# A change to a kernel

A Trainium2 kernel in raw Bass. Each change is traced through the code before it is run; then its result is given, and at the end why.

## The inputs

From the reference program:

~~~python
D_MODEL = 1024
BATCH = 1
SEQ = 512
DEPTH = 1
DEC_BATCH = 8
DEC_SEQ = 8
PAST_LEN = 2048
PAGE_SIZE = 128
MIX_W = D_MODEL
ATT_W = MIX_W // 2
SGU_W = MIX_W - ATT_W
N_ATT_HEADS = 8
D_V = ATT_W // N_ATT_HEADS
D_QK = D_V // 2
N_SGU_GROUPS = 8
SGU_GC = SGU_W // N_SGU_GROUPS
CHUNK = 128
IN_W = 3 * ATT_W + 2 * SGU_W
N_EXPERT_GROUPS = 4
EXPERTS_PER_GROUP = 4
N_EXPERTS = N_EXPERT_GROUPS * EXPERTS_PER_GROUP
TOP_K_IN_GROUP = 2
D_EXPERT = D_MODEL // 2
Q_BLOCK = 128
KV_PAGES_PER_STEP = 8
EPS = 1e-6
kernel_name = "hymba_diffattn_sgu_hmoe_step"
F32 = jnp.float32
_drawn_inputs = setup_inputs
def setup_inputs(seed: int = 0) -> dict:
    key = jax.random.key(seed)
    ks = iter(jax.random.split(key, 48))
    def nrm(shape, scale):
        return jax.random.normal(next(ks), shape, F32) * scale
    n_pages = PAST_LEN // PAGE_SIZE
    n_pool = (5 * DEC_BATCH * n_pages) // 4
    page_table = jax.random.permutation(next(ks), n_pool)[:DEC_BATCH * n_pages].reshape(DEC_BATCH, n_pages).astype(jnp.int32)
    L = DEPTH
    return {
        "x_prompt": nrm((BATCH, SEQ, D_MODEL), 1.0),
        "x_sample": nrm((DEC_BATCH, DEC_SEQ, D_MODEL), 1.0),
        "cache_k": nrm((L, n_pool, PAGE_SIZE, N_ATT_HEADS, 2 * D_QK), 1.0),
        "cache_v": nrm((L, n_pool, PAGE_SIZE, N_ATT_HEADS, D_V), 1.0),
        "page_table": page_table,
        "c_prompt": nrm((BATCH, D_MODEL), 1.0),
        "c_sample": nrm((DEC_BATCH, D_MODEL), 1.0),
        "w_ada": nrm((L, D_MODEL, 6 * D_MODEL), 0.5 * D_MODEL ** -0.5),
        "b_ada": nrm((L, 6 * D_MODEL), 0.02),
        "g_pre_mix": 1.0 + nrm((L, D_MODEL), 0.05),
        "g_post_mix": 1.0 + nrm((L, D_MODEL), 0.05),
        "g_pre_ffn": 1.0 + nrm((L, D_MODEL), 0.05),
        "g_post_ffn": 1.0 + nrm((L, D_MODEL), 0.05),
        "w_in": nrm((L, D_MODEL, IN_W), D_MODEL ** -0.5),
        "lam_q1": nrm((L, D_QK), 0.1),
        "lam_k1": nrm((L, D_QK), 0.1),
        "lam_q2": nrm((L, D_QK), 0.1),
        "lam_k2": nrm((L, D_QK), 0.1),
        "g_subln": 1.0 + nrm((L, D_V), 0.05),
        "sgu_ln_g": 1.0 + nrm((L, SGU_W), 0.05),
        "sgu_ln_b": nrm((L, SGU_W), 0.02),
        "sgu_ws": nrm((L, N_SGU_GROUPS, CHUNK, CHUNK), CHUNK ** -0.5),
        "sgu_bs": 1.0 + nrm((L, N_SGU_GROUPS, CHUNK), 0.02),
        "w_out": nrm((L, MIX_W, D_MODEL), MIX_W ** -0.5),
        "w_rg": nrm((L, D_MODEL, N_EXPERT_GROUPS), D_MODEL ** -0.5),
        "b_rg": nrm((L, N_EXPERT_GROUPS), 0.01),
        "w_re": nrm((L, D_MODEL, N_EXPERTS), D_MODEL ** -0.5),
        "b_re": nrm((L, N_EXPERTS), 0.01),
        "w_gate": nrm((L, N_EXPERTS, D_MODEL, D_EXPERT), D_MODEL ** -0.5),
        "w_up": nrm((L, N_EXPERTS, D_MODEL, D_EXPERT), D_MODEL ** -0.5),
        "w_down": nrm((L, N_EXPERTS, D_EXPERT, D_MODEL), D_EXPERT ** -0.5),
    }
def setup_inputs(seed=0):
    import zlib
    import numpy as np
    out = dict(_drawn_inputs(seed))
    spreads = {}
    factors = {'g_post_ffn': 4.085,
     'lam_q1': 3.72,
     'lam_k1': 4.334,
     'lam_q2': 3.919,
     'lam_k2': 3.804,
     'sgu_bs': 4.377,
     'b_re': 7.126}
    for name, (base, spread) in spreads.items():
        noise = np.random.default_rng([zlib.crc32(name.encode()), seed]).standard_normal(out[name].shape)
        drawn = base * np.exp(spread * noise) if base else spread * noise
        out[name] = __import__('jax').numpy.asarray(drawn.astype(out[name].dtype))
    for name, factor in factors.items():
        out[name] = (out[name] * factor).astype(out[name].dtype)
    return out
~~~

## The kernel

This version passes the check below. Parts that the changes do not touch are left out, as marked.

~~~python
import math
from contextlib import ExitStack
import numpy as np
import concourse.bass as bass
from concourse import mybir
ALU = mybir.AluOpType
ACT = mybir.ActivationFunctionType
F32 = mybir.dt.float32
I32 = mybir.dt.int32
AX = mybir.AxisListType.X
P = 128
D = 1024
KC = D // P
SEQ = 512
SB, ST, NS = 8, 8, 64
TOK = SEQ + NS
NT = 5
PAST, PAGE, NPAGE, NPOOL = 2048, 128, 16, 160
ROWKEYS = 8
PAGEROWS = PAGE // ROWKEYS
H, DV, DQK = 8, 64, 32
HP = H // 2
# ... lines 23 to 27 left out
UNIT = 4096
# ... lines 29 to 36 left out
def constant_table():
# ... lines 38 to 68 left out
    at, parts = {}, []
# ... lines 70 to 72 left out
        at[name] = (n, a.shape[1])
        n += a.shape[1]
        parts.append(a)
    past = -slope * (PAST + t - np.arange(PAST).reshape(2, P, ROWKEYS).transpose(0, 2, 1).reshape(1, PAST))
    return at, np.ascontiguousarray(np.concatenate(parts, 1).astype(np.float32)), \
        np.ascontiguousarray(past.astype(np.float32))
class Layout:
    RING, X, HT, MP = 0, 6 * UNIT, 6 * UNIT + 5120, 6 * UNIT + 9728
    QKT, V, MIX, CST = MP + 4096, MP + 8704, MP + 11264, MP + 16384
# ... lines 82 to 86 left out
        self.qT = self.at(self.QKT, HP * TOK).rearrange("p (h t) -> p h t", h=HP)
        self.kT = self.at(self.QKT + HP * TOK, HP * TOK).rearrange("p (h t) -> p h t", h=HP)
        self.v = self.at(self.V, NT * 512).rearrange("p (t n) -> p t n", t=NT)
        self.mix = self.at(self.MIX, NT * D).rearrange("p (t n) -> p t n", t=NT)
        self.n_small = 0
    def at(self, off, n, p0=0, p1=P):
        return self.sb[p0:p1, off:off + n]
    def cst(self, name, p1=P):
        off, n = self.where[name]
        return self.at(self.CST + off, n, 0, p1)
# ... lines 97 to 100 left out
def chain(eng, sem, start=0):
    count = [start]
    def link(ins):
        count[0] += 1
        ins.then_inc(sem, 1)
        eng.wait_ge(sem, count[0])
    link.count = count
    return link
ADA = [[0, 1, 2, 3], [3, 4, 5, 0], [3, 4, 5, 0]]
WIN = [4, 5, 0, 1, 2]
WIN_ORDER = ["s", "u", "v", "k", "q"]
WIN_COL = {"q": 0, "k": 1, "v": 2, "u": 3, "s": 4}
# ... lines 113 to 118 stand in the diff
         [("ada", r, j, s) for r in (1, 2) for j, s in enumerate(ADA[r])]
def fills(kind, r, j):
    n = STATIC.index(next(u for u in STATIC if u[:3] == (kind, r, j)))
    return sum(u[3] == STATIC[n][3] for u in STATIC[:n + 1])
STATIC_USES = [sum(u[3] == s for u in STATIC) for s in range(6)]
class Program:
# ... lines 125 to 128 left out
        self.PS = ctx.enter_context(nc.psum_tensor("ps", [P, 8, 512], F32))
        self.L = Layout(sb, self.PS, where, ncst)
        L = self.L
# ... lines 132 to 143 left out
        self.mod = nc.dram_tensor("mod_rows", (NS + 1, 6 * D), F32).ap()
# ... lines 145 to 152 left out
        self.lam = L.at(L.take(136), 136)
        self.w_r = L.at(L.take(160), 160).rearrange("p (k n) -> p k n", k=KC)
        self.gsub = L.at(L.take(DV), DV)
        self.stats = L.at(L.take(48), 48)
# ... lines 157 to 159 left out
        self.weights = self.lam[:, 100:110].rearrange("p (t j) -> p t j", t=NT)
        self.x1 = L.at(L.X, NT * D).rearrange("p (t n) -> p t n", t=NT)
    def sem(self, name):
        self.passing.append(self.nc.alloc_semaphore(name=name))
        return self.passing[-1]
    def stand_apart(self, eng):
        eng.sem_inc(self.apart, 1)
# ... lines 167 to 172 left out
    def condition(self, block):
        nc, a, L, PS = self.nc, self.a, self.L, self.PS
# ... lines 175 to 180 left out
        dchain, pchain = self.sem("dve_chain_a"), self.sem("pool_chain_a")
# ... lines 182 to 197 left out
        def evac(eng, t, half, done):
            n = rows(t)
            eng.wait_ge(tr_done, t + 1)
            src = PS[:, 6 + half, :].rearrange("p (k t) -> p k t", k=4)[:, :, 0:n]
            dst = L.hT[:, 4 * half:4 * half + 4, t * P:t * P + n]
            if half == 0:
                eng.activation(dst, src, ACT.Copy).then_inc(done, 1)
            else:
                eng.tensor_copy(dst, src).then_inc(done, 1)
# ... lines 207 to 333 left out
    def load_unit(self, sp, unit):
# ... lines 335 to 337 left out
        dst = self.L.ring[slot].rearrange("p (k n) -> p k n", k=KC)
# ... lines 339 to 368 left out
    def project(self, block):
        nc, a, o, L, PS = self.nc, self.a, self.o, self.L, self.PS
        grp_done, evac_done, post_done, post_ev = (self.sem(n) for n in ("grp_done", "evac_done", "post_done",
                                                                         "post_evac"))
        bn_done, rs_done, vs_ready, u_done, k_out, v_out, vs_out, ln_in = (
            self.sem(n) for n in ("bn_done", "rs_done", "vs_ready", "u_done", "k_out", "v_out", "vs_out", "ln_in"))
        dchain, pchain = self.sem("dve_chain_b"), self.sem("pool_chain_b")
        lam_in, lam_sum, lam_exp = (self.sem(n) for n in ("lam_in", "lam_sum", "lam_exp"))
        self.grp_done, self.evac_done, self.post_ev, self.posts = grp_done, evac_done, post_ev, 3 * NT
        summed = self.sem("summed")
        half = L.mix[0:NS, 3, 0:512]
        lam = self.lam
        self.dist_bias = L.at(L.MP, 4096).rearrange("p (h n) -> p h n", h=H)
# ... lines 382 to 431 left out
        def _(act):
            for n, (c, t) in enumerate(groups):
# ... lines 434 to 459 left out
                else:
                    act.activation(E[n % 4][0:r], src, ACT.Copy,
                                   scale=DQK ** -0.5 if c == "q" else 1.0).then_inc(evac_done, 1)
# ... lines 463 to 469 left out
        def _(dve):
            link = chain(dve, dchain)
            def post(m):
# ... lines 473 to 478 left out
                if c == "s":
                    bias = self.bsT if t < 4 else self.bs8
# ... lines 481 to 483 left out
                else:
                    dst = L.kT if c == "k" else L.qT
                    dve.tensor_copy(dst[:, :, t * P:t * P + r],
                                    bank.rearrange("p (h t) -> p h t", h=HP)[:, :, 0:r]).then_inc(post_ev, 1)
# ... lines 488 to 493 left out
            for n, (c, t) in enumerate(groups):
                r = rows(t)
                e = E[n % 4][0:r]
                if t == 4:
                    dve.wait_ge(grp_done, n + 1)
                    link(dve.tensor_copy(half, PS[NS:P, n % 4, :]))
                    dve.tensor_tensor(PS[0:NS, n % 4, :], PS[0:NS, n % 4, :], half, ALU.add).then_inc(summed, 1)
                if c == "s":
                    dve.wait_ge(evac_done, n + 1)
                    link(dve.bn_stats(self.stats[0:r, 0:6], e))
                    dve.bn_aggr(mv[0:r], self.stats[0:r, 0:6]).then_inc(bn_done, 1)
                    dve.wait_ge(rs_done, t + 1)
# ... lines 506 to 508 left out
                elif c == "u":
# ... lines 510 to 513 left out
                    dve.tensor_tensor(L.mix[0:r, t, 512:], e, L.mix[0:r, t, 512:], ALU.mult).then_inc(u_done, 1)
# ... lines 515 to 535 left out
        def _(pe):
# ... lines 537 to 559 left out
            for n, (c, t) in enumerate(groups):
# ... lines 561 to 576 left out
                else:
                    for k in range(KC // 2):
                        for c0, kk in ((0, k), (NS, k + KC // 2)):
                            last = pe.matmul(PS[c0:c0 + NS, n % 4, :], L.hT[:, kk, SEQ:TOK], w[:, kk, :],
                                             start=k == 0, stop=k == KC // 2 - 1)
                last.then_inc(grp_done, 1)
# ... lines 583 to 589 left out
    def load_pages(self, pool, cache, b, half, slot, k):
        index = self.ints[:, 80 + slot:81 + slot]
        pool.tensor_copy(index, self.ints[:, bass.ds(64 + 2 * b + half, 1)]).then_inc(self.staged, 1)
        pool.wait_ge(self.staged, k + 1)
# ... lines 594 to 603 stand in the diff
                                 self.gsub[0:r].unsqueeze(1).to_broadcast([r, H, DV]), ALU.mult)
    def power(self, pool, link, ss, n, r, scale, done):
        link(pool.tensor_scalar(ss[0:r], ss[0:r], scale, EPS, ALU.mult, ALU.add))
# ... lines 607 to 624 stand in the diff
        @block.gpsimd
        def _(pool):
            link = chain(pool, pchain)
            pool.wait_ge(self.ada_done, 3)
            pool.wait_ge(self.grp_done, 5 * NT)
            for k, (cache, b, slots) in enumerate(((self.ck, 0, K_SLOT[0]), (self.ck, 1, K_SLOT[1]),
                                                   (self.cv, 0, V_SLOT))):
                for half in range(2):
                    self.load_pages(pool, cache, b, half, slots[half], 2 * k + half)
# ... lines 634 to 667 stand in the diff
                        act.wait_ge(pv_done, m - 1)
                    act.activation(at[m % 2][:, 0:i + 1, :],
                                   PS[:, 4 + m % 2, 0:P * (i + 1)].rearrange("p (b q) -> p b q", q=P),
                                   ACT.Copy).then_inc(at_done, 1)
        @block.vector
        def _(dve):
            link = chain(dve, dchain)
            dve.wait_ge(self.mod_out, 16 * 3)
# ... lines 676 to 741 stand in the diff
                        pe.wait_ge(o_read, i - 1)
                    for c in COLS:
                        for b in range(i + 1):
                            last = pe.matmul(PS[c:c + 64, 6 + i % 2, DV * h:DV * h + DV],
                                             at[m % 2][:, b, c:c + 64],
                                             L.v[:, b, DV * h:DV * h + DV], start=b == 0, stop=b == i)
                    last.then_inc(pv_done, 1)
# ... lines 749 to 761 stand in the diff
        osb = L.at(n0 + 11456, 256, 0, NS)
# ... lines 763 to 776 stand in the diff
                    step(2 * i + 3, 1, True, True)
                    step(2 * i + 4, 0, True, True)
                step(SB - 1, 1, True, True)
                step(SB, 0, False, True)
            @block.sync
            def _(sp):
                sp.wait_ge(k_tr, 16 * (SB - 1))
# ... lines 784 to 788 left out
            def _(pool):
                def refill(b, par, k, count):
                    if k:
                        for half in range(2):
                            pool.wait_ge(k_tr, 16 * b + 8 * half + 8)
                            self.load_pages(pool, self.ck, b + 2, half, K_SLOT[par][half], count + half)
                    if differs(b, 0):
                        for half in range(2):
                            if half == 0:
                                pool.wait_ge(pv_done, b)
                            if differs(b, SB):
                                self.load_pages(pool, self.cv, b, half, V_SLOT[half], count + (2 if k else 0) + half)
                        pool.wait_ge(o_ready, b)
# ... lines 802 to 807 stand in the diff
                    refill(2 * i + 2, 0, True, 8 * i + 12)
                refill(5, 1, True, 24)
                refill(6, 0, False, 28)
                refill(7, 1, False, 30)
                refill(8, 0, False, 32)
                pool.wait_ge(o_out[0], 16 * 4)
# ... lines 814 to 820 stand in the diff
                        if ch >= 2:
                            act.wait_ge(s_done, 5 * b + ch - 1)
                        elif differs(b, 0):
                            act.wait_ge(s_done, 5 * b - 2 + ch)
                        act.activation(kt[ch % 2][:, h, :], PS[:, h, :], ACT.Copy).then_inc(kt_act, 1)
                def step(b, par, keys, vals):
# ... lines 827 to 831 left out
                    if vals:
                        act.wait_ge(pt_done, 3 * f + 1)
                        if differs(f, 0):
                            act.wait_ge(pv_done, f)
                        act.activation(at[:, 0:8, :], PS[:, 6, :].rearrange("p (g n) -> p g n", g=8),
                                       ACT.Copy).then_inc(at_act, 1)
                    if keys:
                        evac(b, 3)
                    if vals:
                        act.wait_ge(pt_done, 3 * f + 3)
                        act.activation(at[0:NS, 16, :], PS[0:NS, 6, 0:NS], ACT.Copy).then_inc(at_act, 1)
                        act.wait_ge(pv_done, f + 1)
                        act.activation(osb, PS[NS:P, 7, 0:256], ACT.Copy).then_inc(o_hi, 1)
                    if keys:
                        act.wait_ge(m_ready, b + 1)
                        act.activation(S[par], S[par], ACT.Exp, bias=nm[:, par:par + 1],
                                       accum_out=sums[:, par:par + 1]).then_inc(exp_done, 1)
# ... lines 849 to 864 stand in the diff
                        if ch >= 2:
                            dve.wait_ge(s_done, 5 * b + ch - 1)
                        elif differs(b, 0):
                            dve.wait_ge(s_done, 5 * b - 2 + ch)
                        dve.tensor_copy(kt[ch % 2][:, h, :], PS[:, h, :]).then_inc(kt_dve, 1)
                def bias_max(b, ch, par):
                    n = 512 if ch < 4 else NS
                    dve.wait_ge(s_done, 5 * b + ch + 1)
                    self.stand_apart(dve)
                    dve.tensor_tensor_reduce(out=S[par][:, 512 * ch:512 * ch + n],
                                             in0=PS[:, 4 + (par + ch) % 2, 0:n],
# ... lines 876 to 882 stand in the diff
                        if differs(b, 0) and differs(b, 1):
                            dve.wait_ge(s_done, 5 * b - 5)
                        dve.tensor_copy(qst[par], qbd[:, bass.ds(b, 1)].rearrange("p b h g t -> p (b h) (g t)")
                                        ).then_inc(q_st, 1)
                        if differs(b, 0):
                            dve.wait_ge(s_read, 5 * b)
                        dve.tensor_copy(own, L.cst("own")[:, bass.ds(56 - ST * b, NS)]).then_inc(own_st, 1)
                    if vals:
                        dve.wait_ge(exp_done, f + 1)
                        dve.reciprocal(rs[:, 1 - par:2 - par], sums[:, 1 - par:2 - par]).then_inc(rs_done, 1)
                        dve.wait_ge(rs_done, f + 1)
                        if differs(f, 0) and differs(f, 1):
                            dve.wait_ge(pt_done, 3 * (f - 1))
                        dve.tensor_scalar_mul(coef[1 - par], base, rs[:, 1 - par:2 - par]).then_inc(c_ready, 1)
# ... lines 897 to 906 left out
                    if vals:
                        dve.wait_ge(pt_done, 3 * f + 2)
                        if differs(f, 0):
                            dve.wait_ge(pv_done, f)
                        dve.tensor_copy(at[:, 8:16, :], PS[:, 6, :].rearrange("p (g n) -> p g n", g=8)
                                        ).then_inc(at_dve, 1)
                    if keys:
                        bias_max(b, 3, par)
                        dve.wait_ge(own_st, b + 1)
                        bias_max(b, 4, par)
                        dve.wait_ge(s_read, 5 * b + 5)
                        dve.tensor_reduce(nm[:, par:par + 1], mx, AX, ALU.max, negate=True).then_inc(m_ready, 1)
                    if vals:
                        dve.wait_ge(o_hi, f + 1)
                        dve.wait_ge(pv_done, f + 1)
                        dve.tensor_tensor(osum.rearrange("p g d -> p (g d)"), PS[0:NS, 7, 0:256], osb,
                                          ALU.add).then_inc(o_lo, 1)
                        dve.wait_ge(o_lo, f + 1)
                        dve.tensor_tensor(osum, osum, L.cst("diag", NS).unsqueeze(2).to_broadcast([NS, 4, DV]),
                                          ALU.mult).then_inc(o_own, 1)
                        dve.wait_ge(o_own, f + 1)
                        if not isinstance(f, int) or f >= 2:
# ... lines 929 to 935 stand in the diff
                    slot = K_SLOT[par][ch // 2]
                    if ch % 2 == 0:
                        pe.wait_ge(self.pages_full[slot], 16 + 8 * (b - par))
                    kp = L.ring[slot].rearrange("p (g n) -> p g n", g=NPAGE // 2)
                    for h in range(HP):
# ... lines 941 to 943 left out
                        for g in range(4):
                            last = pe.transpose(PS[:, h, P * g:P * g + P], kp[:, 4 * (ch % 2) + g, P * h:P * h + P],
                                                L.cst("ident"))
                        last.then_inc(k_tr, 1)
                def scores(b, ch, par):
# ... lines 949 to 952 left out
                    if ch >= 2 or differs(b, 0):
                        pe.wait_ge(s_read, 5 * b + ch - 1)
                    for h in range(HP):
                        rhs = kt[ch % 2][:, h, :] if ch < 4 else L.kT[:, h, SEQ:TOK]
                        last = pe.matmul(bank[32 * h:32 * h + 32, 0:512 if ch < 4 else NS], qst[par][:, h, :], rhs,
                                         start=True, stop=True)
                    last.then_inc(s_done, 1)
                def weights(f, part, par):
                    if part:
                        pe.wait_ge(at_act if part == 1 else at_dve, 2 * f + 1 if part == 1 else f + 1)
                    else:
                        pe.wait_ge(c_ready, f + 1)
                        if differs(f, 0):
                            pe.wait_ge(at_act, 2 * f)
                    if part < 2:
                        for g in range(8):
                            page = 8 * part + g
                            for c in COLS:
                                last = pe.matmul(PS[c:c + 64, 6, NS * g:NS * g + NS],
                                                 S[par][:, P * page + c:P * page + c + 64], coef[par],
                                                 start=True, stop=True)
                    else:
                        last = pe.matmul(PS[0:NS, 6, 0:NS], S[par][:, PAST:PAST + NS], coef[par], start=True, stop=True)
                    last.then_inc(pt_done, 1)
                def values(f):
                    if differs(f, 0):
                        pe.wait_ge(o_lo, f)
                        pe.wait_ge(o_hi, f)
                    pe.wait_ge(at_act, 2 * f + 2)
                    pe.wait_ge(at_dve, f + 1)
# ... lines 983 to 994 left out
                    last.then_inc(pv_done, 1)
                def step(b, par, keys, vals):
# ... lines 997 to 1026 left out
    def merge(self, block):
        nc, a, L, PS = self.nc, self.a, self.L, self.PS
# ... lines 1029 to 1040 left out
        dchain, pchain = self.sem("dve_chain_e"), self.sem("pool_chain_e")
        mod = [L.at(L.MP + D * i, D) for i in range(6)]
        g_post, g_pre = L.at(L.QKT + 2048, D), L.at(L.QKT + 3072, D)
        sq = L.at(L.QKT + 4096, 512, 0, NS)
        hv = [L.at(L.V + D * i, D) for i in range(2)]
        osb = L.at(L.V + 2048, 512, 0, NS)
# ... lines 1047 to 1049 left out
        ss8, ss1, ss2 = st[:, 16:24], self.ssq, self.rstd
# ... lines 1051 to 1054 left out
        def take(name, n, base=[r0, L.HT + 4096]):
# ... lines 1056 to 1112 left out
        def _(act):
# ... lines 1114 to 1120 left out
            def evac_h2(t):
# ... lines 1122 to 1125 left out
                act.activation(h2T[t % 2][:, 0:4, 0:m],
                               PS[:, 5, :].rearrange("p (k t) -> p k t", k=4)[:, :, 0:m], ACT.Copy).then_inc(h2_ev, 1)
# ... lines 1128 to 1142 left out
            for t in range(NT):
# ... lines 1144 to 1151 left out
                act.activation(hv[t % 2][0:n], proj(t, n), ACT.Square, accum_out=ss1[0:n, t:t + 1]).then_inc(sq1, 1)
# ... lines 1153 to 1157 left out
                act.activation(hv[t % 2][0:n], self.x1[0:n, t, :], ACT.Square,
                               accum_out=ss2[0:n, t:t + 1]).then_inc(sq2, 1)
# ... lines 1160 to 1163 left out
            act.activation(eg, eg, ACT.Exp).then_inc(exp_out, 1)
            act.wait_ge(exp_in, 2)
            act.activation(ee, ee, ACT.Exp).then_inc(exp_out, 1)
# ... lines 1167 to 1171 left out
        def _(dve):
# ... lines 1173 to 1201 left out
            for t in range(NT):
# ... lines 1203 to 1222 left out
                    read_logits(t - 1)
                dve.wait_ge(rs2, t + 1)
                dve.wait_ge(x1_done, t + 1)
                link(dve.scalar_tensor_tensor(h, x1, ss2[0:n, t:t + 1], mod[i + 1][0:n], ALU.mult, ALU.mult))
# ... lines 1227 to 1234 stand in the diff
            read_logits(NT - 1)
            dve.wait_ge(log_read, NT)
            def bc(x, k):
                return x.unsqueeze(2).to_broadcast([P, NT, k])
            def first_max(dst, vals, top):
                link(dve.tensor_tensor(dst, vals, bc(top, 4), ALU.is_equal))
                link(dve.tensor_tensor(dst, dst, L.cst("desc").unsqueeze(1).to_broadcast([P, NT, 4]), ALU.mult))
                link(dve.tensor_reduce(rk, dst, AX, ALU.max))
                link(dve.tensor_tensor(dst, dst, bc(rk, 4), ALU.is_equal))
# ... lines 1244 to 1248 left out
            ogb = og.unsqueeze(3).to_broadcast([P, NT, 4, 4])
# ... lines 1250 to 1294 left out
            dve.tensor_tensor(R, row.unsqueeze(2).to_broadcast([P, 10, P]),
                              L.cst("row").unsqueeze(1).to_broadcast([P, 10, P]), ALU.is_equal).then_inc(picks_done, 1)
            C4 = C.rearrange("p (t j) c -> p t j c", j=2)
            dve.tensor_tensor(C4, C4, L.cst("token").unsqueeze(2).unsqueeze(3).to_broadcast([P, NT, 2, NTILE]),
                              ALU.mult).then_inc(dchain, 1)
            link.count[0] += 1
            dve.wait_ge(dchain, link.count[0])
# ... lines 1302 to 1314 left out
        def _(pe):
            def mix_tr(t):
# ... lines 1317 to 1320 left out
                if t == 4:
                    pe.wait_ge(mix_ready, 1)
# ... lines 1323 to 1389 left out
        L = self.L
# ... lines 1391 to 1396 left out
    def experts(self, block):
        nc, L, PS = self.nc, self.L, self.PS
# ... lines 1399 to 1407 left out
        def looped(eng, step):
            for e in range(3):
                step(e, e % 2, True, True)
            with eng.Fori(0, (MAIN - 4) // 2) as i:
                step(2 * i + 3, 1, True, True)
                step(2 * i + 4, 0, True, True)
            step(MAIN - 1, 1, True, False)
            step(MAIN, 0, False, False)
        @block.sync
        def _(sp):
# ... lines 1418 to 1421 left out
            def step(e, par):
# ... lines 1423 to 1434 left out
        def _(pool):
# ... lines 1436 to 1448 left out
            def step(e, par, here, ahead):
# ... lines 1450 to 1453 left out
        def _(act):
# ... lines 1455 to 1458 left out
            def step(e, par, here, ahead):
# ... lines 1460 to 1476 left out
        def _(dve):
# ... lines 1478 to 1481 left out
            def step(e, par, here, ahead):
# ... lines 1483 to 1497 left out
        def _(pe):
# ... lines 1499 to 1532 left out
            def step(e, par, here, ahead):
# ... lines 1534 to 1548 left out
    def later_tiles(self, block):
        nc, L, PS = self.nc, self.L, self.PS
# ... lines 1551 to 1557 left out
        def looped(eng, tile):
            many = eng.value_load(self.ints[0:1, 48 + OVER:49 + OVER], min_val=0, max_val=OVER)
            with eng.If(many > 0):
                with eng.Fori(0, OVER) as j:
                    with eng.If(many > j):
                        tile(j)
                        eng.wait_ge(y_out, 16 * j + 16)
                        self.stand_apart(eng)
# ... lines 1566 to 1635 left out
    def combine(self, block):
        nc, a, o, L = self.nc, self.a, self.o, self.L
        y_in = [self.sem(f"h_y_in{t}") for t in range(NT)]
        sq, rs, out_done, stored = (self.sem("h_" + n) for n in ("sq", "rs", "out", "stored"))
        dchain, pchain, y_done = self.sem("dve_chain_h"), self.sem("pool_chain_h"), self.sem("h_y")
        yb = [[L.at(D * (2 * t + j), D) for j in range(2)] for t in range(NT)]
        ga, g, scaled = self.ga[0:2], self.ga[2], self.sem("h_scaled")
# ... lines 1643 to 1655 left out
        def _(act):
            def scale(t):
                act.wait_ge(y_in[t], 32)
                act.activation(yb[t][0][0:rows(t)], yb[t][0][0:rows(t)], ACT.Copy,
                               scale=self.weights[0:rows(t), t, 0:1]).then_inc(scaled, 1)
            scale(0)
            for t in range(NT):
# ... lines 1663 to 1666 left out
                act.activation(yb[t][1][0:n], yb[t][0][0:n], ACT.Square,
                               accum_out=self.rstd[0:n, t:t + 1]).then_inc(sq, 1)
        @block.vector
        def _(dve):
# ... lines 1671 to 1674 left out
            def finish(t):
                n = rows(t)
                dve.wait_ge(rs, t + 1)
                y = yb[t][0][0:n]
                link(dve.scalar_tensor_tensor(y, y, self.rstd[0:n, t:t + 1], ga[t // 4][0:n], ALU.mult, ALU.mult))
                dve.tensor_tensor(y, y, self.x1[0:n, t, :], ALU.add).then_inc(out_done, 1)
# ... lines 1681 to 1717 left out
def kernel(**inputs):
# ... lines 1719 to 1721 left out
    _, table, past = constant_table()
# ... lines 1723 to 1730 left out
~~~

## The check

Each version is built for the chip and then run in the instruction-level simulator with its race detector on. The run must end, and the outputs must be finite and agree with the reference within bounds. A version can fail by a data race, a semaphore race, a deadlock, NaN or inf, wrong values, a read of memory that it has not written, or a refusal by the build. The simulator fills memory that was never written with NaN and refuses most reads of bytes that still belong to an earlier tile.

## Change 1, to the kernel above

~~~diff
--- before.py
+++ after.py
@@ -113,6 +113,7 @@
 ADA_AFTER = [("k", 2), ("q", 2)]
 K_SLOT = [[0, 1], [2, 3]]
 V_SLOT = [4, 5]
+DEEP = 5
 W_OUT = [0, 1]
 EXPERT = [[2, 3, 4], [5, 0, 1]]
 STATIC = [("ada", 0, j, s) for j, s in enumerate(ADA[0])] + [("win", 0, c, s) for c, s in enumerate(WIN)] + \
@@ -594,10 +595,11 @@
         self.stand_apart(pool)
         pool.indirect_dma_start(self.L.ring[slot], None, cache,
                                 bass.IndirectOffsetOnAxis(ap=index, axis=0)).then_inc(self.pages_full[slot], 16)
-    def head_norm(self, dve, link, o, sq, ss, dst, r, need, give, k):
-        heads = o.rearrange("p (h d) -> p h d", h=H)
+    def head_squares(self, dve, link, o, sq, ss, r, need):
         link(dve.tensor_tensor(sq, o, o, ALU.mult))
         dve.tensor_reduce(ss[0:r], sq.rearrange("p (h d) -> p h d", h=H), AX, ALU.add).then_inc(need, 1)
+    def head_scale(self, dve, link, o, ss, dst, r, give, k):
+        heads = o.rearrange("p (h d) -> p h d", h=H)
         dve.wait_ge(give, k)
         link(dve.tensor_tensor(heads, heads, ss[0:r].unsqueeze(2).to_broadcast([r, H, DV]), ALU.mult))
         return dve.tensor_tensor(dst.rearrange("p (h d) -> p h d", h=H), heads,
@@ -607,18 +609,23 @@
         pool.tensor_tensor(ss[0:r], ss[0:r], self.L.cst("half", r)[:, 0:n], ALU.pow).then_inc(done, 1)
     def attend_prompt(self, block):
         nc, a, L, PS = self.nc, self.a, self.L, self.PS
-        (s_done, s_read, m_ready, exp_done, a_ready, t_done, at_done, pv_done, o_read, ss_ready, ss_power) = (
-            self.sem("c_" + n) for n in ("scores", "scores_read", "max", "exp", "weights", "transposed", "evacuated",
+        (s_done, s_read, exp_done, a_ready, t_done, at_done, pv_done, o_read, ss_ready, ss_power) = (
+            self.sem("c_" + n) for n in ("scores", "scores_read", "exp", "weights", "transposed", "evacuated",
                                          "pv", "o_read", "ss_ready", "ss_power"))
+        cf_ready = self.sem("c_ratio")
         dchain, pchain, zeroed = self.sem("dve_chain_c"), self.sem("pool_chain_c"), self.sem("c_zeroed")
+        self.past_in, self.qbd_ready = self.sem("c_past_in"), self.sem("c_qbd")
+        self.ss_ready, self.ss_power, self.o_read = ss_ready, ss_power, o_read
+        self.dchain_c, self.pchain_c = dchain, pchain
         n0 = L.X
-        pb = [[L.at(n0 + 4096 + 1024 * i + 512 * j, 512) for j in range(2)] for i in range(3)]
+        pb = [[L.at(n0 + 2048 + 1024 * i + 512 * j, 512) for j in range(2)] for i in range(DEEP)]
         at = [L.at(n0 + 7168 + 512 * i, 512).rearrange("p (b q) -> p b q", b=4) for i in range(2)]
-        osb, sq = L.at(n0 + 8192, 512), L.at(n0 + 8704, 512)
-        ss = self.stats[:, 16:24]
-        mx, nm, sums, cf, r1 = (L.at(n0 + 9216 + 64 * i, 64) for i in range(5))
-        qz = [L.at(n0 + 2048 * i, 2048).rearrange("p (h g q) -> p h g q", h=HP, g=4) for i in range(2)]
-        q_zero = self.sem("c_q_zero")
+        sq = L.at(n0 + 8192, 512)
+        ss = self.ss_c = self.stats[:, 16:24]
+        nm, sums, cf, r1 = (L.at(n0 + 9216 + 64 * i, 64) for i in range(4))
+        self.past = L.at(n0, PAST)
+        self.qbd = L.at(n0 + 12608, SB * P).rearrange("p (b h g t) -> p b h g t", b=SB, h=HP, g=4)
+        self.base = L.at(n0 + 12224, NS)
         lam = self.lam
         work = [(i, h) for i in range(4) for h in range(H)]
         N = len(work)
@@ -634,34 +641,34 @@
             link(pool.memset(L.mix[:, 4, 0:512], 0.0))
             pool.dma_start(self.y_rows[MAIN * P:].rearrange("(p r) (c n) -> p (r c) n", p=P, n=512),
                            L.mix[:, 4:5, 0:512].to_broadcast([P, 2 * OVER, 512])).then_inc(zeroed, 16)
-            for i in range(4):
-                pool.wait_ge(ss_ready, i + 1)
-                self.power(pool, link, ss, H, P, 1.0 / DV, ss_power)
+            for m in range(N):
+                q = 2 * m
+                pool.wait_ge(exp_done, q + 2)
+                pool.tensor_scalar(cf[:, q:q + 1], sums[:, q:q + 1], lam[:, 133:134], sums[:, q + 1:q + 2],
+                                   ALU.mult, ALU.divide).then_inc(cf_ready, 1)
+                if m % H == 6 and m // H >= 1:
+                    pool.wait_ge(ss_ready, m // H)
+                    self.power(pool, link, ss, H, P, 1.0 / DV, ss_power)
+            self.pchain_c_at = link.count[0]
             pool.wait_ge(zeroed, 16)
         @block.scalar
         def _(act):
-            def place_q(i):
-                if i >= 2:
-                    act.wait_ge(s_done, 2 * H * (i - 1))
-                for g in range(4):
-                    act.activation(qz[i % 2][:, :, g, :], L.qT[:, :, P * i:P * i + P], ACT.Copy,
-                                   scale=L.cst("group")[:, g:g + 1]).then_inc(q_zero, 1)
             act.wait_ge(self.post_ev, self.posts)
             act.wait_ge(self.mod_out, 16 * 3)
             act.wait_ge(self.mod_outs, 16 * 12)
-            place_q(0)
-            for n in range(N + 2):
+            act.wait_ge(self.grp_done, 5 * NT)
+            act.dma_start(self.past, a["past_bias"]).then_inc(self.past_in, 16)
+            for n in range(N + 3):
                 if n < N:
-                    act.wait_ge(m_ready, n + 1)
                     w = P * (work[n][0] + 1)
                     for j in range(2):
                         q = 2 * n + j
-                        act.activation(pb[n % 3][j][:, 0:w], pb[n % 3][j][:, 0:w], ACT.Exp, bias=nm[:, q:q + 1],
+                        act.wait_ge(s_read, q + 1)
+                        act.activation(pb[n % DEEP][j][:, 0:w], pb[n % DEEP][j][:, 0:w], ACT.Exp,
+                                       bias=nm[:, q:q + 1], scale=-1.0,
                                        accum_out=sums[:, q:q + 1]).then_inc(exp_done, 1)
-                if n % H == 3 and n // H < 3:
-                    place_q(n // H + 1)
-                if n >= 2:
-                    m = n - 2
+                if n >= 3:
+                    m = n - 3
                     i, h = work[m]
                     act.wait_ge(t_done, m + 1)
                     if m >= 2:
@@ -676,66 +683,78 @@
             dve.wait_ge(self.mod_outs, 16 * 12)
             def weights(m):
                 w, q = P * (work[m][0] + 1), 2 * m
-                p1, p2 = pb[m % 3][0][:, 0:w], pb[m % 3][1][:, 0:w]
-                dve.wait_ge(exp_done, 2 * m + 2)
-                link(dve.reciprocal(cf[:, q:q + 1], sums[:, q + 1:q + 2]))
-                link(dve.scalar_tensor_tensor(cf[:, q:q + 1], sums[:, q:q + 1], lam[:, 133:134], cf[:, q:q + 1],
-                                              ALU.mult, ALU.mult))
+                p1, p2 = pb[m % DEEP][0][:, 0:w], pb[m % DEEP][1][:, 0:w]
+                dve.wait_ge(cf_ready, m + 1)
                 dve.scalar_tensor_tensor(p1, p2, cf[:, q:q + 1], p1, ALU.mult, ALU.add).then_inc(a_ready, 1)
-            def finish(i):
+            def normed(i):
                 dve.wait_ge(pv_done, H * (i + 1))
                 l1 = sums[:, 16 * i:16 * i + 16].rearrange("p (h j) -> p h j", j=2)[:, :, 0]
                 link(dve.reciprocal(r1[:, 0:H], l1))
-                dve.tensor_tensor(osb.rearrange("p (h d) -> p h d", h=H),
+                dve.tensor_tensor(L.mix[:, i, 0:512].rearrange("p (h d) -> p h d", h=H),
                                   PS[:, 6 + i % 2, :].rearrange("p (h d) -> p h d", h=H),
                                   r1[:, 0:H].unsqueeze(2).to_broadcast([P, H, DV]), ALU.mult).then_inc(o_read, 1)
+            def squares(i):
                 dve.wait_ge(o_read, i + 1)
-                self.head_norm(dve, link, osb, sq, ss, L.mix[:, i, 0:512], P, ss_ready, ss_power, i + 1)
-            for n in range(N + 1):
+                self.head_squares(dve, link, L.mix[:, i, 0:512], sq, ss, P, ss_ready)
+            def scaled(i):
+                self.head_scale(dve, link, L.mix[:, i, 0:512], ss, L.mix[:, i, 0:512], P, ss_power, i + 1)
+            for n in range(N + 2):
                 if n < N:
                     i, h = work[n]
                     w, q = P * (i + 1), 2 * n
-                    if n >= 3:
-                        dve.wait_ge(t_done, n - 2)
+                    if n >= DEEP:
+                        dve.wait_ge(t_done, n - DEEP + 1)
                     for j in range(2):
                         dve.wait_ge(s_done, 2 * n + j + 1)
-                        dve.tensor_tensor_reduce(out=pb[n % 3][j][:, 0:w], in0=PS[:, 2 * (n % 2) + j, 0:w],
-                                                 in1=self.dist_bias[:, h, 384 - P * i:512], scale=1.0, scalar=-3e38,
-                                                 op0=ALU.add, op1=ALU.max,
-                                                 accum_out=mx[:, q + j:q + j + 1]).then_inc(s_read, 1)
-                    dve.wait_ge(s_read, 2 * n + 2)
-                    dve.tensor_scalar_mul(nm[:, q:q + 2], mx[:, q:q + 2], -1.0).then_inc(m_ready, 1)
-                if n >= 1:
-                    weights(n - 1)
-                if n % H == 4 and n // H >= 1:
-                    finish(n // H - 1)
-            finish(3)
+                        dve.tensor_tensor_reduce(out=pb[n % DEEP][j][:, 0:w], in0=PS[:, 2 * (n % 2) + j, 0:w],
+                                                 in1=self.dist_bias[:, h, 384 - P * i:512], scale=-1.0, scalar=3e38,
+                                                 op0=ALU.add, op1=ALU.min,
+                                                 accum_out=nm[:, q + j:q + j + 1]).then_inc(s_read, 1)
+                if n == 1:
+                    for h in range(HP):
+                        dve.tensor_tensor(self.qbd[:, :, h, :, :],
+                                          L.qT[:, h, SEQ:TOK].rearrange("p (b t) -> p b t", b=SB).unsqueeze(2)
+                                          .to_broadcast([P, SB, 4, ST]),
+                                          L.cst("group").unsqueeze(1).unsqueeze(3).to_broadcast([P, SB, 4, ST]),
+                                          ALU.mult).then_inc(self.qbd_ready, 1)
+                    dve.scalar_tensor_tensor(self.base, L.cst("sel2"), self.lam[:, 133:134], L.cst("sel1"),
+                                             ALU.mult, ALU.add).then_inc(self.qbd_ready, 1)
+                if n >= 2:
+                    weights(n - 2)
+                if n < N and n // H >= 1:
+                    if n % H == 5:
+                        normed(n // H - 1)
+                    if n % H == 6:
+                        squares(n // H - 1)
+                    if n % H == 7:
+                        scaled(n // H - 1)
+            normed(3)
+            self.dchain_c_at = link.count[0]
         @block.tensor
         def _(pe):
             pe.wait_ge(self.evac_done, 5 * NT)
             pe.wait_ge(self.post_ev, self.posts)
             pe.wait_ge(self.mod_sb, 12)
-            for n in range(N + 3):
+            for n in range(N + 4):
                 if n < N:
                     i, h = work[n]
                     if n >= 2:
                         pe.wait_ge(s_read, 2 * (n - 1))
-                    if h == 0:
-                        pe.wait_ge(q_zero, 4 * (i + 1))
                     for j in range(2):
-                        pe.matmul(PS[:, 2 * (n % 2) + j, 0:P * (i + 1)], qz[i % 2][:, h // 2, 2 * (h % 2) + j, :],
-                                  L.kT[:, h // 2, 0:P * (i + 1)], start=True, stop=True).then_inc(s_done, 1)
-                if 2 <= n < N + 2:
-                    m = n - 2
+                        r = 32 * (2 * (h % 2) + j)
+                        pe.matmul(PS[:, 2 * (n % 2) + j, 0:P * (i + 1)], L.qT[r:r + 32, h // 2, P * i:P * i + P],
+                                  L.kT[r:r + 32, h // 2, 0:P * (i + 1)], start=True, stop=True).then_inc(s_done, 1)
+                if 3 <= n < N + 3:
+                    m = n - 3
                     pe.wait_ge(a_ready, m + 1)
                     if m >= 2:
                         pe.wait_ge(at_done, m - 1)
                     for b in range(work[m][0] + 1):
-                        last = pe.transpose(PS[:, 4 + m % 2, P * b:P * b + P], pb[m % 3][0][:, P * b:P * b + P],
+                        last = pe.transpose(PS[:, 4 + m % 2, P * b:P * b + P], pb[m % DEEP][0][:, P * b:P * b + P],
                                             L.cst("ident"))
                     last.then_inc(t_done, 1)
-                if n >= 3:
-                    m = n - 3
+                if n >= 4:
+                    m = n - 4
                     i, h = work[m]
                     pe.wait_ge(at_done, m + 1)
                     if h == 0 and i >= 2:
@@ -749,13 +768,13 @@
     def attend_sample(self):
         nc, a, L, PS = self.nc, self.a, self.L, self.PS
         names = ("k_tr", "kt_act", "kt_dve", "scores", "s_read", "q_st", "max", "exp", "coef", "pt", "at_act",
-                 "at_dve", "pv", "o_hi", "o_lo", "o_ready", "past_in")
+                 "at_dve", "pv", "o_hi", "o_lo", "o_ready")
         (k_tr, kt_act, kt_dve, s_done, s_read, q_st, m_ready, exp_done, c_ready, pt_done, at_act, at_dve, pv_done,
-         o_hi, o_lo, o_ready, past_in) = (self.sem("d_" + n) for n in names)
+         o_hi, o_lo, o_ready) = (self.sem("d_" + n) for n in names)
         o_out = [self.sem("d_o_out0"), self.sem("d_o_out1")]
-        dchain, own_st, rs_done, o_own = (self.sem("d_" + n) for n in ("setup", "own_st", "reciprocal", "o_own"))
+        own_st, rs_done, o_own = (self.sem("d_" + n) for n in ("own_st", "reciprocal", "o_own"))
         n0 = L.X
-        past = L.at(n0, PAST)
+        past, base, qbd = self.past, self.base, self.qbd
         S = [L.at(n0 + 2048 + 2112 * i, 2112) for i in range(2)]
         kt = [L.at(n0 + 6272 + 2048 * i, 2048).rearrange("p (h n) -> p h n", h=HP) for i in range(2)]
         at = L.at(n0 + 10368, 17 * NS).rearrange("p (g n) -> p g n", g=17)
@@ -763,14 +782,14 @@
         osum = L.at(n0 + 11712, 256, 0, NS).rearrange("p (g d) -> p g d", g=4)
         om = [L.at(n0 + 11968 + DV * i, DV, 0, NS) for i in range(2)]
         coef = [L.at(n0 + 12096 + NS * i, NS) for i in range(2)]
-        base = L.at(n0 + 12224, NS)
         qst = [L.at(n0 + 12288 + P * i, P).rearrange("p (h n) -> p h n", h=HP) for i in range(2)]
         own = L.at(n0 + 12544, NS)
-        qbd = L.at(n0 + 12608, SB * P).rearrange("p (b h g t) -> p b h g t", b=SB, h=HP, g=4)
         mx, nm, sums, rs = self.stats[:, 0:5], self.stats[:, 8:10], self.stats[:, 10:12], self.stats[:, 12:14]
         with nc.Block() as block:
-            def looped(eng, step):
+            def looped(eng, step, between=None):
                 step(0, 0, True, False)
+                if between:
+                    between()
                 step(1, 1, True, True)
                 step(2, 0, True, True)
                 with eng.Fori(0, SB // 2 - 2) as i:
@@ -802,6 +821,8 @@
                         self.stand_apart(pool)
                         pool.dma_start(self.o_sample[bass.ds(b - 1, 1)].rearrange("a r d -> r (a d)"),
                                        om[1 - par]).then_inc(o_out[1 - par], 16)
+                pool.wait_ge(self.ss_ready, 4)
+                self.power(pool, chain(pool, self.pchain_c, self.pchain_c_at), self.ss_c, H, P, 1.0 / DV, self.ss_power)
                 refill(0, 0, True, 6)
                 with pool.Fori(0, 2) as i:
                     refill(2 * i + 1, 1, True, 8 * i + 8)
@@ -814,7 +835,6 @@
                 pool.wait_ge(o_out[1], 16 * 4)
             @block.scalar
             def _(act):
-                act.dma_start(past, a["past_bias"]).then_inc(past_in, 16)
                 def evac(b, ch):
                     for h in range(2):
                         act.wait_ge(k_tr, 16 * b + 4 * ch + h + 1)
@@ -849,16 +869,6 @@
                 looped(act, step)
             @block.vector
             def _(dve):
-                for h in range(HP):
-                    last = dve.tensor_tensor(qbd[:, :, h, :, :],
-                                             L.qT[:, h, SEQ:TOK].rearrange("p (b t) -> p b t", b=SB).unsqueeze(2)
-                                             .to_broadcast([P, SB, 4, ST]),
-                                             L.cst("group").unsqueeze(1).unsqueeze(3).to_broadcast([P, SB, 4, ST]),
-                                             ALU.mult)
-                last = dve.scalar_tensor_tensor(base, L.cst("sel2"), self.lam[:, 133:134], L.cst("sel1"),
-                                                ALU.mult, ALU.add)
-                last.then_inc(dchain, 1)
-                dve.wait_ge(dchain, 1)
                 def evac(b, ch):
                     for h in (2, 3):
                         dve.wait_ge(k_tr, 16 * b + 4 * ch + h + 1)
@@ -876,7 +886,12 @@
                                              in1=past[:, 512 * ch:512 * ch + n] if ch < 4 else own,
                                              scale=1.0, scalar=-3e38, op0=ALU.add, op1=ALU.max,
                                              accum_out=mx[:, ch:ch + 1]).then_inc(s_read, 1)
-                dve.wait_ge(past_in, 16)
+                dve.wait_ge(self.past_in, 16)
+                dve.wait_ge(self.qbd_ready, HP + 1)
+                mix3, last_sq = L.mix[:, 3, 0:512], L.mix[:, 4, 0:512]
+                link = chain(dve, self.dchain_c, self.dchain_c_at)
+                def prompt_norm():
+                    self.head_scale(dve, link, mix3, self.ss_c, mix3, P, self.ss_power, 4)
                 def step(b, par, keys, vals):
                     f = b - 1
                     if keys:
@@ -929,7 +944,9 @@
                             dve.wait_ge(o_out[1 - par], 8 * (f - (1 - par)))
                         dve.tensor_reduce(om[1 - par], osum.rearrange("p g d -> p d g"), AX, ALU.add
                                           ).then_inc(o_ready, 1)
-                looped(dve, step)
+                dve.wait_ge(self.o_read, 4)
+                self.head_squares(dve, link, mix3, last_sq, self.ss_c, P, self.ss_ready)
+                looped(dve, step, prompt_norm)
             @block.tensor
             def _(pe):
                 def transposes(b, ch, par):
@@ -1227,8 +1244,9 @@
                 dve.tensor_tensor(h, h, mod[i + 2][0:n], ALU.add).then_inc(h2_done, 1)
                 if t == 1:
                     dve.wait_ge(o_in, 16 * SB)
-                    self.head_norm(dve, link, osb, sq, ss8, L.mix[0:NS, 4, 0:512], NS, ss_ready, ss_power, 1
-                                   ).then_inc(mix_ready, 1)
+                    self.head_squares(dve, link, osb, sq, ss8, NS, ss_ready)
+                    self.head_scale(dve, link, osb, ss8, L.mix[0:NS, 4, 0:512], NS, ss_power, 1
+                                    ).then_inc(mix_ready, 1)
                     dve.wait_ge(mod_in_s, 16 * 3)
                     modulation(3, NS)
             evac_h2(NT - 1)
~~~

### Trace

1. Hunks in order.
- `DEEP = 5` is new.
- `head_norm` is split into `head_squares` and `head_scale`.
- The prompt set-up gains `cf_ready`, `past_in` and `qbd_ready`. It drops `qz`, `osb` and `mx`, makes `pb` five deep from `n0 + 2048`, and places `past`, `qbd` and `base` here.
- Pool now computes `cf` and runs the powers at m = 14, 22, 30.
- ACT loses `place_q`, loads `past` and runs the exponentials with `scale=-1.0`.
- DVE stores negated scores with a `min`, writes `qbd` and `base` at n == 1, and splits the finish over three trips.
- PE contracts 32 rows of `qT`/`kT` directly and runs one trip later.
- `attend_sample` loses its setup of `qbd` and gains the fourth block's norm.
- `merge` calls the two halves of the split helper.

2. Prompt memory map, in words from n0 = X.
- The layout gives HT = X+5120, MP = X+9728 and QKT = MP+4096 = X+13824.
- `past` is 0..2048, `pb` 2048..7168, `at` 7168..8192, `sq` 8192..8704, and `nm`, `sums`, `cf`, `r1` 9216..9472. These are disjoint and end below MP.
- `base` is 12224..12288 and `qbd` is 12608..13632. Both lie above MP, so the question is what lives there during the prompt.

3. `self.dist_bias = L.at(L.MP, 4096).rearrange("p (h n) -> p h n", h=H)` covers X+9728..X+13824, 512 words a head.
- Relative to MP, `base` is 2496..2560, which is head 4, columns 448..512.
- `qbd` is 2880..3904: head 5 columns 320..512, all of head 6, and head 7 columns 0..320.
- The prompt still reads it: `in1=self.dist_bias[:, h, 384 - P * i:512]`. The overlap is real; its timing follows.

4. DVE by hand.
- n=0 reads head 0 and n=1 reads head 1, columns 384..512. Then `if n == 1:` writes four slices of `qbd` and then `base`.
- n=4 (i=0, h=4) reads head 4 columns 384..512, of which 448..512 now hold `base`.
- n=5 reads head 5 columns 384..512 and n=6 head 6 columns 384..512, both wholly `qbd`. n=7 reads head 7 columns 384..512, which is untouched.
- n=15 (i=1, h=7) reads from column 256, so 256..320 are overwritten. n=30 (i=3, h=6) reads 512 words of `qbd`.
- No printed line rewrites `dist_bias` after n=1. The removed code wrote `qbd` in `attend_sample`, after the last prompt read.

5. Does the overwritten bias matter to the output? For heads 5 and 6 the distance terms, and any mask carried in that table, are replaced by query values times a group factor. For head 4 the last 64 columns become `base`. The attention weights of three heads change in every query block, and head 7's from i=1 on. These feed `L.mix[:, i, 0:512]` and then the prompt output. The replacement values are bounded, and the exponent still subtracts the extremum of what was formed, so the exponentials lie in (0, 1] and the sums stay positive. The damage is finite.

6. Would the overlap be reported as a race first? The writer and reader are both DVE. The Trainium skill's VectorE page warns that without a wait a same-engine read after write can be stale, so an order must be found. Head 4's read at n=4 waits for `s_done` 9. PE issues that after `pe.wait_ge(s_read, 6)`, and counts 5 and 6 come from DVE's n=2 reductions, which follow `base` on DVE. The removed setup also put only `last.then_inc(dchain, 1)` on the fifth of its writes, so one later DVE increment stood for the four `qbd` writes before it. By that path the overwrite is ordered and the values are simply wrong. A detector that credits only the incrementing instruction could report a race instead; that stays second.

7. Sign of the negated scores. With `scale=-1.0`, `ALU.min` and `scalar=3e38`, the scheme works if the scale multiplies the sum PS + bias: `nm` is minus the maximum, and exp(-out + nm) is the old value. If the scale multiplied PS alone, the bias would be reversed, since no hunk alters the table. The Trainium skill does not say which; either way the result is finite.

8. Deadlock check on the prompt.
- DVE n=5 waits for `t_done` 1. PE gives it at n=3 after `a_ready` 1, which DVE gives at n=2 after Pool's `cf_ready` 1, which needs `exp_done` 2. This is satisfiable.
- At n=14 DVE runs squares(0). Pool at m=14 waits for `exp_done` 30, which needs `s_read` 30 from that same trip's earlier reductions, and then `ss_ready` 1. DVE n=15 waits for `ss_power` 1, which Pool can give.
- normed(0) at n=13 waits for `pv_done` 8, reached on PE's trip 11, which needs `s_read` 20, `a_ready` 9 and `at_done` 8. No cycle appears.
- The last trips: DVE runs weights(31) at n=33 and PE finishes m=31 at n=35, after which normed(3) proceeds.

9. PE operands. `r` is 0, 32, 64 or 96 with 32 rows, matching the row-tile starts the tensor engine page lists. Trip n uses banks 0 and 1 or 2 and 3, one per j, so two row tiles never meet in a bank within a trip. Trip n waits for `s_read` 2(n-1) before reusing a bank pair. Clean.

10. Sample phase. `head_squares` on `mix3` increments `ss_ready` to 4 before `looped`. Pool waits for 4, runs the power before `refill(0, ...)`, and brings `ss_power` to 4; `prompt_norm` waits for that after step 0. `last_sq` uses `mix[:, 4]` after Pool waited for `zeroed` 16. The DVE waits on `past_in` 16 and `qbd_ready` HP+1 = 5 match their increments. In `merge`, `osb` is scaled as before.

11. Weighing. The certain fault is writing `base` and `qbd` at n == 1 inside the live `dist_bias`, met from n=4 on every schedule. The printed order makes it a finite error rather than an unordered access; a race report is the main alternative. The forecast is a run that ends with prompt outputs outside the bounds.

Verdict before the run: it gives wrong values (chance of passing: 4 in 100).

### Result

The version was refused by the build.

~~~text
AssertionError: tensor_scalar on nc.gpsimd: op0=mult and op1=divide must each be one of bypass, add, subtract, mult, max, min, is_equal, is_gt, is_ge, is_le, is_lt, the Pool engine's TENSOR_SCALAR op set (neuron-cc: NCC_IXCG966 "Instruction engine check failed (Pool)"; a bit-vector op pair is a Vector-engine-only form there, NCC_IBIR766). not_equal and the bit-vector ops run on nc.vector.tensor_scalar; divide, pow, mod and abs_max on neither engine's tensor_scalar
  line 1746, in kernel: build(nc, a, o)
  line 1727, in build: p.attend_prompt(block)
  line 632, in attend_prompt: @block.gpsimd
  line 647, in _: pool.tensor_scalar(cf[:, q:q + 1], sums[:, q:q + 1], lam[:, 133:134], sums[:, q + 1:q + 2],
~~~

## Trying a fix

The message refuses Pool's `tensor_scalar` with op0=mult and op1=divide, traced to line 647, the change's new `cf` line; divide is in neither engine's `tensor_scalar` set. No trace step found this. A repair must form `sums[q]*lam/sums[q+1]` from legal operations, still on Pool. `power` already builds with `ALU.pow` against `cst("half")`, whose exponent is likely -0.5, since its result multiplies as an inverse root. That power squared is the reciprocal. Column q+1 of `cf` is free as scratch, and linked steps order it. No other printed `tensor_scalar` uses divide. Behind the refusal stands the fault of steps 3 and 4: `base` and `qbd` overwrite `dist_bias`. Their writes must follow the last bias read, so they move to trip N behind `s_read` 2*N.

~~~diff
--- before.py
+++ after.py
@@ -645,6 +645,9 @@
                 q = 2 * m
                 pool.wait_ge(exp_done, q + 2)
-                pool.tensor_scalar(cf[:, q:q + 1], sums[:, q:q + 1], lam[:, 133:134], sums[:, q + 1:q + 2],
-                                   ALU.mult, ALU.divide).then_inc(cf_ready, 1)
+                inv = cf[:, q + 1:q + 2]
+                link(pool.tensor_tensor(inv, sums[:, q + 1:q + 2], L.cst("half")[:, 0:1], ALU.pow))
+                link(pool.tensor_tensor(inv, inv, inv, ALU.mult))
+                pool.tensor_scalar(cf[:, q:q + 1], sums[:, q:q + 1], lam[:, 133:134], inv,
+                                   ALU.mult, ALU.mult).then_inc(cf_ready, 1)
                 if m % H == 6 and m // H >= 1:
                     pool.wait_ge(ss_ready, m // H)
@@ -711,5 +714,6 @@
                                                  op0=ALU.add, op1=ALU.min,
                                                  accum_out=nm[:, q + j:q + j + 1]).then_inc(s_read, 1)
-                if n == 1:
+                if n == N:
+                    dve.wait_ge(s_read, 2 * N)
                     for h in range(HP):
                         dve.tensor_tensor(self.qbd[:, :, h, :, :],
~~~

Pool now uses only mult and the `pow` form already present, and `pchain_c_at` is taken after the loop, so it counts the added links. Trip N exists because DVE runs N + 2 trips, and `s_read` reaches 2*N on the trip before. The sample's wait for `qbd_ready` HP + 1 still matches. Remaining risks are the unseen `half` table, pointer scalars on Pool, the meaning of `scale=-1.0` and the 32-row operands. A pass is somewhat more likely than not. Chance of passing: 68 in 100.

The patched version passed the check.

The run confirms both hunks together: the version builds and its outputs agree, which also bears out the guess at `half`; it was not run on a chip. The cure keeps the ratio on Pool in three instructions. Moving `qbd` and `base` gives up their early place in the prompt. No run tested that hunk, or its wait for `s_read`, alone. The statement that Pool now uses only mult and the `pow` form is too narrow: `power` still has `ALU.add`, which is on the allowed list. Nor must a repair keep the ratio on Pool: the vector form before the change was legal too.

## Why change 1 failed

The rule that decides is the builder's list for Pool's `tensor_scalar`, given in the message: both ops must be on it, and a legal first op does not excuse the second. Before the change these lines were protected because the vector stream formed the ratio with `dve.reciprocal` and a `scalar_tensor_tensor` whose two ops are both `ALU.mult`.

The trace in hindsight. Step 8 took up Pool's `cf` work only for its waits and did not ask whether the instruction is legal; step 9 checked operands for PE alone. No step quoted `ALU.mult, ALU.divide`. That such a pair builds on Pool was assumed silently. The printed code gave reason to ask: `power` keeps `mult, add` in `tensor_scalar` but puts `ALU.pow` in a `tensor_tensor`. The exact op list is in the message.

The overlap in steps 3 to 5 recounts correctly. The wrong values it predicts were not run: the failing version stops at the build, and the patched version writes `qbd` and `base` only after the last bias read. Step 11 should not have ranked that fault first, and its forecast of a run that ends with wrong outputs is false, since the version never ran. Step 7 left the reach of the scale open; agreement of the patched version with the reference fits a scale that multiplies the sum of score and bias.

To carry over. When arithmetic moves to another engine or is fused into one instruction, check each ALU op against that engine's allowed set for that instruction before tracing values or order. A build refusal precedes any fault at run time, however certain.
